# A change to a kernel

A Trainium2 kernel in Tile. Each change is traced through the code before it is run; then its result is given, and at the end why.

## The inputs

From the reference program:

~~~python
D_MODEL = 1024
BATCH = 1
SEQ = 256
DEPTH = 2
CHUNK = 64
Q_BLOCK = 128
EPS = 1e-6
MAX_OFFSET = 4096
HG_HEADS = 4
HG_DK = 128
HG_DV = 128
HG_WIDTH = HG_HEADS * HG_DV
MLA_HEADS = 8
MLA_NOPE = 64
MLA_ROPE = 32
MLA_V = 64
MLA_Q_LORA = 384
MLA_KV_LORA = 256
MLA_DQK = MLA_NOPE + MLA_ROPE
MLA_WIDTH = MLA_HEADS * MLA_V
ROPE_BASE = 10000.0
N_EXPERTS = 16
N_GROUPS = 4
EXPERTS_PER_GROUP = N_EXPERTS // N_GROUPS
TOPK_GROUPS = 1
TOP_K = 2
D_EXPERT = 512
IN_SIZES = (HG_HEADS * HG_DK,
            HG_HEADS * HG_DK,
            HG_HEADS * HG_DV,
            HG_WIDTH,
            MLA_Q_LORA,
            MLA_KV_LORA,
            MLA_ROPE,
            2 * D_MODEL)
IN_COLS = int(sum(IN_SIZES))
IN_SPLITS = tuple(int(v) for v in np.cumsum(IN_SIZES)[:-1])
GRID_W = 64
CTX_LEN = 256
N_MIXERS = 4
BLOCK = 128
WINDOW = 128
WIN_HEADS = 16
WIN_KV = 4
WIN_HD = 64
AX_HEADS = 8
AX_KV = 2
AX_HD = 128
ML_HEADS = 4
ML_DK = 128
ML_DV = 256
ML_CHUNK = 128
D_FF = 2816
def setup_inputs(seed=0):
    out = dict(first_inputs(seed))
    for name, value in second_inputs(seed + 1).items():
        if name != "x":
            out[name + "_2"] = value
    return out
def setup_inputs(seed=0):
    import zlib
    import numpy as np
    out = dict(_drawn_inputs(seed))
    spreads = {}
    factors = {'norm1_g': 3.889,
     'hg_lb_logits': 3.277,
     'hg_norm_g': 3.274,
     'q_norm_g': 3.676,
     'kv_norm_g': 5.863,
     'win_q_norm_2': 8.0,
     'win_k_norm_2': 8.0,
     'win_sink_2': 8.0}
    for name, (base, spread) in spreads.items():
        noise = np.random.default_rng([zlib.crc32(name.encode()), seed]).standard_normal(out[name].shape)
        drawn = base * np.exp(spread * noise) if base else spread * noise
        out[name] = jnp.asarray(drawn.astype(out[name].dtype))
    for name, factor in factors.items():
        out[name] = (out[name] * factor).astype(out[name].dtype)
    return out
~~~

## The kernel

This version passes the check below. Parts that the changes do not touch are left out, as marked.

~~~python
from contextlib import ExitStack, contextmanager, nullcontext
import numpy as np
import concourse.bass as bass
import concourse.tile as tile
from concourse import mybir
from concourse._compat import with_exitstack
F32 = mybir.dt.float32
F32R = mybir.dt.float32r
BF = mybir.dt.bfloat16
I32 = mybir.dt.int32
AF = mybir.ActivationFunctionType
OP = mybir.AluOpType
# ... lines 13 to 16 left out
KD = D // 128
EPS = 1e-6
NE = 16
SL = 64
# ... lines 21 to 35 left out
def _tables(which):
# ... lines 37 to 43 left out
        at = sum(x.shape[1] for x in parts)
# ... lines 45 to 58 left out
        same = p[:, None] // m == p[None, :] // m
# ... lines 60 to 63 left out
    put("slots", np.broadcast_to(1 + np.arange(SL), (128, SL)))
# ... lines 65 to 87 left out
def tile_kernel(ctx, tc, A, out, dbg=None, stop=None):
    nc = tc.nc
    uid = [0]
    def nm(p="t"):
        uid[0] += 1
        return f"{p}_{uid[0]}"
    def pool(name, bufs=1, space=None, es=ctx, side=None):
        kw = dict(name=name, bufs=bufs)
# ... lines 96 to 99 left out
        return es.enter_context(tc.tile_pool(reuse_waits="tile", **kw))
# ... lines 101 to 104 left out
    ring = pool("ring", bufs=6)
# ... lines 106 to 110 left out
    def early(n):
        p = tc.cur_priority
        tc.cur_priority = p - n
        yield
# ... lines 115 to 152 left out
        at = 0
# ... lines 154 to 233 left out
    for b, at, v in ((0, SLOTS - 1, 0), (1, SLOTS - 1, 1), (1, SLOTS + 15, 2)):
# ... lines 235 to 325 left out
    def gain(key, part, gname, goff, name, v=0, t=None, half=None):
# ... lines 327 to 330 left out
        ks = slice(4 * hs[0], 4 * hs[-1] + 4)
        V.scalar_tensor_tensor(t[:, ks], mods[key].t[:, v, 8 * part:8 * part + 8][:, ks], 1.0, colr(gname, goff, KD)[:, ks], op0=OP.add,
# ... lines 333 to 358 left out
    def norm_stats(x, pp, sp, also):
# ... lines 360 to 365 left out
        r = sp.tile([128, T], F32, name=nm("rs"), tag="rs", bufs=1)
# ... lines 367 to 371 left out
    def norm_split(x, gn, sh, pp, sp, w, hh=None, hl=None, before=None, late=None, r=None):
# ... lines 373 to 395 left out
        else:
# ... lines 397 to 404 left out
            r1 = sp.tile([128, T], F32, name=nm("r1"), tag="r1", bufs=1)
            r = sp.tile([128, T], F32, name=nm("rs"), tag="rs", bufs=1)
# ... lines 407 to 436 left out
        r, at = [], 0
# ... lines 438 to 472 left out
    def token_mix(l):
        key = (0, l)
        with ExitStack() as es:
# ... lines 476 to 482 left out
            bufs = {"t1": 6, "z": 6, "t2": 4, "ad": 1, "mk": 1, "at": 2, "st3": 2, "kpe": 1, "rq": 1, "tb": 1, "sm": 4}
            class SP:
                def tile(self, shape, dt, name=None, tag=None, bufs=None, bufs_=bufs):
                    tag = {"sq": "t1", "rs": "t1", "adas": "ad", "s2": "t2", "p": "t2", "pT": "t2", "adar": "sm"}.get(tag, tag)
                    return (sq_ if tag in mixing else sp_).tile(shape, dt, name=name, tag=tag, bufs=bufs_[tag])
# ... lines 488 to 491 left out
            class PP:
                def tile(self, shape, dt, name=None, tag=None):
                    return pp.tile(shape, dt, name=name, tag=tag, bufs={"ps": 1, "ad": 1, "mm": 3, "lv": 2, "o": 1}[tag])
# ... lines 495 to 511 left out
            def first_mods():
                del todo[:4]
                t = ctile([128, KD], name="gn1_0")
                for half in range(2):
# ... lines 516 to 518 left out
                    yield half, gain(key, 1, "norm1_g", 0, None, t=t, half=half)
# ... lines 520 to 631 left out
            def recur(s):
                r = R[s]
                po = P.tile([128, 2, T], F32, name=nm("o"), tag="o")
                for i in range(2):
                    for t in range(2):
# ... lines 637 to 644 left out
                        at = sp.tile([128, 128], F32, name=nm("at"), tag="at")
# ... lines 646 to 653 left out
                        yield
# ... lines 655 to 756 left out
            def attend():
                for hb in range(4):
# ... lines 759 to 778 left out
                    yield
# ... lines 780 to 873 left out
                    V.tensor_copy(gainp[32 * b:32 * b + 32, v].rearrange("p (i q) -> p i q", i=2),
                                  tp2[0:32, 0:64].rearrange("p (q v i b) -> p v b i q", q=4, v=2, i=2)[:, v, b])
            V.tensor_tensor(wrg, wrt, experts.gn[:, :, None].to_broadcast([128, KD, NE]), OP.mult)
            for k in range(KD):
                PE.matmul(lg[:, 64:64 + NE], mod(key, 3, k).to_broadcast([128, 128]), wrt[:, k], start=(k == 0), stop=(k == KD - 1), skip_group_check=True)
            S.copy(logit0, lg[:, 64:64 + NE])
            for n in range(4):
                ps = dense2(P, split_w(load_w(A["w_out"][l], 0, 8, 256 * n, 256), hlp, 8), mga, 8)
                for e in range(2):
                    k = 2 * n + e
                    V.scalar_tensor_tensor(xT[:, k], ps[:, e], mod(key, 2, k), xT[:, k], op0=OP.mult, op1=OP.add)
                    squares(k)
                    for t in range(2):
                        PE.matmul(lg[:, NE * t:NE * t + NE], xT[:, k, 128 * t:128 * t + 128], wrg[:, k], start=False, stop=(k == KD - 1), skip_group_check=True)
                ada(f"o{n}")
            S.copy(lgs, lg[:, 0:2 * NE].rearrange("p (t e) -> p t e", t=2))
        dump(f"x_tm{l}", xT)
        return experts
    class Experts:
        def __init__(self, l):
            self.l, self.es, self.n = l, ExitStack(), 0
            self.order = [(0, 0, i) for i in range(4)]
            for e in range(1, NE):
                self.order += [(e, 0, i) for i in range(4)] + [(e - 1, 1, i) for i in range(2)]
            self.order += [(NE - 1, 1, i) for i in range(2)]
            self.issued = 0
            self.wts = {}
            self.ext = pool(nm("ringx"), 4, es=self.es)
        def early(self):
            rings.insert(0, self.ext)
            self.ahead(1)
            rings.remove(self.ext)
        def turns(self, es):
            widen(es, 6)
            rings.extend([self.ext] * 4)
            es.callback(lambda: [rings.remove(self.ext) for _ in range(4)])
        def spare(self):
            n = len(rings)
            for p in range(len(self.order) - 6, len(self.order)):
                if rings[p % n] is ring:
                    last = [x % n for x in range(len(self.order) - 6, len(self.order))]
                    i = next(i for i in range(n) if i not in last and rings[i] is not ring)
                    rings[p % n], rings[i] = rings[i], rings[p % n]
        def ahead(self, n):
            l = self.l
            while n > 0 and self.order:
                e, j, i = self.order.pop(0)
                self.n += 1
                if j and e == NE - 1:
                    w = wtile(4, 512)
                    for h in range(2):
                        nc.sync.dma_start(w[:, 2 * h:2 * h + 2],
                                          A["w_down"][l, e][256 * h:256 * h + 256, 512 * i:512 * i + 512].rearrange("(p k) n -> p k n", k=2))
                else:
                    w = load_runs(A["w_down"][l, e], 256 * i, 2) if j else load_runs(A["w_up" if i % 2 else "w_gate"][l, e], 512 * (i // 2), 4)
                self.wts.setdefault((e, j), []).append(w)
                n -= 1
    def moe(l, experts):
        key = (0, l)
        with ExitStack() as es:
            es.enter_context(experts.es)
            wts = experts.wts
            experts.turns(es)
            mp = pool("moe", 1, es=es)
            sp = pool("moes", 2, es=es)
            pp = pool("moep", 1, PSUM, es)
            def ps_(tag="gu", shape=(128, 512)):
                return pp.tile(list(shape), F32, name=nm("ps"), tag=tag, bufs={"gu": 2, "t": 1, "y": 1, "yT": 1}[tag])
            class PP:
                def tile(self, shape, dt, name=None, tag=None):
                    return ps_("gu")
            P = PP()
            xps = ps_("yT", (128, KD, T)).rearrange("p (t a) b -> p t (a b)", t=2)
            for k in range(KD):
                for t in range(2):
                    PE.transpose(xps[:, t, 128 * k:128 * k + 128], xT[:, k, 128 * t:128 * t + 128], ident)
            rt = mp.tile([128, 4, 2, NE], F32, name="rt")
            sc_, bi, cmb, pos = (rt[:, i] for i in range(4))
            for t in range(2):
                V.scalar_tensor_tensor(sc_[:, t], lgs[:, t], rtok[:, t:t + 1], logit0, op0=OP.mult, op1=OP.add)
            V.tensor_scalar(sc_, sc_, CLAMP, None, op0=OP.max)
            sigmoid_(sc_, sc_)
            V.tensor_tensor(bi, sc_, rbias[:, None, :].to_broadcast([128, 2, NE]), OP.add)
            be = sp.tile([128, 4, SL], F32, name=nm("be"), tag="heo", bufs=1).rearrange("p a b -> p (a b)")[:, 0:128].rearrange("p (n i j) -> p n i j", i=4, j=4)
            bg = mp.tile([128, 2, 4, 4], F32, name="bg")
            ws = mp.tile([128, 6, 8], F32, name="ws")
            pw6 = mp.tile([128, 8, 6], F32, name="pw6")
            mx = mp.tile([128, 2, 2], F32, name="mx")
            b4 = bi.rearrange("p t (g e) -> p (t g) e", e=4)
            g4 = ws[:, 4].rearrange("p (t g) -> p t g", t=2)
            def ahead(m, v):
                n = m.shape[1]
                V.tensor_tensor(m, v[:, :, :, None].to_broadcast([128, n, 4, 4]), v[:, :, None, :].to_broadcast([128, n, 4, 4]), OP.is_ge)
            def ahead_low(m, v):
                n = m.shape[1]
                for i in range(1, 4):
                    V.tensor_tensor(m[:, :, i, 0:i], v[:, :, i:i + 1].to_broadcast([128, n, i]), v[:, :, 0:i], OP.is_gt)
            ahead(be, b4)
            V.tensor_tensor(pw6[:, :, 0:3], b4[:, :, 0:3], b4[:, :, 1:4], OP.add)
            V.tensor_tensor(pw6[:, :, 3:5], b4[:, :, 0:2], b4[:, :, 2:4], OP.add)
            V.tensor_tensor(pw6[:, :, 5:6], b4[:, :, 0:1], b4[:, :, 3:4], OP.add)
            ahead_low(be, b4)
            V.tensor_reduce(ws[:, 4], pw6, axis=AX.X, op=OP.max)
            wins = ws[:, 0:4].rearrange("p i n -> p (i n)").rearrange("p (n e) -> p n e", e=4)
            V.tensor_reduce(wins, be, axis=AX.X, op=OP.add)
            ahead(bg, g4)
            V.tensor_scalar(wins, wins, 2.5, None, op0=OP.is_gt)
            ahead_low(bg, g4)
            gw = ws[:, 5].rearrange("p (t g) -> p t g", t=2)
            V.tensor_reduce(gw, bg, axis=AX.X, op=OP.add)
            V.tensor_scalar(gw, gw, 3.5, None, op0=OP.is_gt)
            mkb = mp.tile([128, 2, NE], BF, name="mkb")
            V.tensor_tensor(mkb.rearrange("p t (g e) -> p (t g) e", e=4), wins, ws[:, 5][:, :, None].to_broadcast([128, 8, 4]), OP.mult)
            pc = ps_("t")
            PE.matmul(pc[:, 0:16], trib, mkb[:, 0], start=True, stop=True, skip_group_check=True)
            PE.matmul(pc[:, 16:32], onesb, mkb[:, 0], start=False, stop=False, skip_group_check=True)
            PE.matmul(pc[:, 16:32], trib, mkb[:, 1], start=False, stop=True, skip_group_check=True)
            PE.matmul(pc[:, 32:48], onesb, mkb[:, 0], start=False, stop=False, skip_group_check=True)
            PE.matmul(pc[:, 32:48], onesb, mkb[:, 1], start=False, stop=True, skip_group_check=True)
            cnt = mp.tile([1, NE], I32, name="cnt")
            V.tensor_copy(cnt, pc[0:1, 32:48])
            V.scalar_tensor_tensor(pos, pc[:, 0:32].rearrange("p (t e) -> p t e", t=2), 1.0, mkb, op0=OP.add, op1=OP.mult)
            V.tensor_tensor(cmb, mkb, sc_, OP.mult)
            V.tensor_reduce(mx[:, 0], cmb, axis=AX.X, op=OP.add)
            V.reciprocal(mx[:, 1], mx[:, 0])
            V.tensor_tensor(cmb, cmb, mx[:, 1][:, :, None].to_broadcast([128, 2, NE]), OP.mult)
            dump(f"cmb{l}", cmb)
            ht = [mp.tile([128, 2, D], F32R, name=f"ht{i}") for i in range(2)]
            slots = C("slots")
            def rows(g):
                for t in range(2):
                    sl = slice(512 * g, 512 * g + 512)
                    x_ = xps[:, t, sl].rearrange("p (c k) -> p k c", k=4)
                    h_, l_ = [x[:, t, sl].rearrange("p (k c) -> p k c", k=4) for x in ht]
                    S.activation(h_, x_, AF.Copy, scale=rtok[:, t:t + 1])
                    V.scalar_tensor_tensor(l_, x_, rtok[:, t:t + 1], h_.bitcast(F32), op0=OP.mult, op1=OP.subtract)
            rows(0)
            tc.keep_in_program_order(S.preload_act_table_set("silu_and_others"))
            def gained(dst, ps, k0, n):
                for i in range(n):
                    k = k0 + i
                    if k % 2:
                        S.activation(dst[:, k], ps[:, i], AF.Identity, scale=gainp[:, 0, k:k + 1], bias=gainp[:, 1, k:k + 1])
                    else:
                        V.tensor_scalar(dst[:, k], ps[:, i], gainp[:, 0, k:k + 1], gainp[:, 1, k:k + 1], op0=OP.mult, op1=OP.add)
            def gather(dst, cols_, ks):
                for k0 in ks:
                    ps = ps_("gu")
                    for k in range(k0, k0 + 2):
                        for t in range(2):
                            for i in range(2):
                                PE.matmul(ps[:, (k - k0) * T:(k - k0) * T + T], ht[i][:, t, 128 * k:128 * k + 128], cols_(t),
                                          start=(k == k0 and t == 0 and i == 0), stop=(t == 1 and i == 1), skip_group_check=True)
                    gained(dst, ps.rearrange("p (k n) -> p k n", n=T), k0, 2)
            def scatter_tab(pg, e, pt, w, n=2):
                pw = sp.tile([128, 2, n, 128 // n], F32, name=nm("pw"), tag="pw", bufs=1)
                ps = ps_("t")
                for t in range(2):
                    V.tensor_scalar(pw[:, t], pg(t).bitcast(F32)[:, None, :].to_broadcast([128, n, 128 // n]), cmb[:, t, e:e + 1], None, op0=OP.mult)
                    PE.transpose(ps[:, 128 * t:128 * t + 128], pw[:, t].rearrange("p a b -> p (a b)"), ident)
                j = sp.tile([128, T], BF, name=nm("jk"), tag="jk", bufs=1)
                S.activation(j, ps[:, :T], AF.Copy, accum_out=w)
                V.tensor_scalar(pt, ps[:, :T], 0.0, None, op0=OP.is_gt)
            def gate_up(ps, xg, off, wg, wu, ks=range(KD)):
                for k in ks:
                    PE.matmul(ps[0:64], xg[:, k, off:off + SL], wg[k // 4][:, k % 4], start=(k == 0), stop=(k == KD - 1), skip_group_check=True)
                    m = PE.matmul(ps[64:128], xg[:, k, off:off + SL], wu[k // 4][:, k % 4], start=(k == 0), stop=(k == KD - 1), skip_group_check=True)
                return m
            def gate_up_few(ps, xg, off, wg, wu, ks=range(KD)):
                for k in ks:
                    for i, w in enumerate((wg, wu)):
                        for c in range(2):
                            r = 64 * i + 32 * c
                            m = PE.matmul(ps[r:r + 32, 0:256], xg[:, k, off:off + SL // 2], w[k // 4][:, k % 4, 256 * c:256 * c + 256],
                                          start=(k == 0), stop=(k == KD - 1), skip_group_check=True)
                return m
            def swiglu(ps, tag):
                n = ps.shape[1]
                x_ = sp.tile([128, 512], F32, name=nm("gx"), tag=tag, bufs=1)[64:128, 0:n]
# ... lines 1053 to 1055 left out
            def turn(x_, he):
                pt = ps_("t")
                for j in range(4):
                    PE.transpose(pt[:, SL * j:SL * j + SL], x_[:, 256 * (j // 2):256 * (j // 2) + 256].rearrange("p (c k) -> p k c", k=2)[:, j % 2],
                                 ident[64:128, 64:128])
                V.tensor_copy(he, pt[:, :4 * SL].rearrange("p (j s) -> p j s", j=4))
            def turn_few(x_, he, pad=False):
                if pad:
                    V.memset(he[:, :, SL // 2:], 0.0)
                pt = ps_("t")
                for j in range(2):
                    PE.transpose(pt[:, SL * j:SL * j + SL], x_.rearrange("p (c k) -> p k c", k=2)[:, j], ident[64:128, 64:128])
                V.tensor_copy(he[:, :, 0:SL // 2].rearrange("p (c j) s -> p j c s", c=2),
                              pt[:, :2 * SL].rearrange("p (j c s) -> p j c s", j=2, c=2))
            def cut(e, j, h):
                wd = wts[e, 1]
                return wd[h][:, j] if e == NE - 1 else wd[j // 2][:, j % 2, 512 * h:512 * h + 512]
            def down_mm(py, he, e, js):
                for j in js:
                    PE.matmul(py[0:64], he[:, j], cut(e, j, 0), start=(j == 0), stop=(j == 3), skip_group_check=True)
                    m = PE.matmul(py[64:128], he[:, j], cut(e, j, 1), start=(j == 0), stop=(j == 3), skip_group_check=True)
                return m.ins
            def weighted(py, w, y):
                S.activation(y[0], py, AF.Copy, scale=w)
                V.scalar_tensor_tensor(y[1], py, w, y[0].bitcast(F32), op0=OP.mult, op1=OP.subtract)
            def down(he, e, w, y, tag):
                py = ps_(tag)
                m = down_mm(py, he, e, range(4))
                weighted(py, w, y)
                yield m
            def down_few(he, e, w, y, tag):
                py = ps_(tag)
                for j in range(4):
                    for g in range(4):
                        m = PE.matmul(py[32 * g:32 * g + 32, 0:256], he[:, j, 0:SL // 2], cut(e, j, g // 2)[:, 256 * (g % 2):256 * (g % 2) + 256],
                                      start=(j == 0), stop=(j == 3), skip_group_check=True)
                    if j == 1:
                        yield m.ins
                S.activation(y[0], py[:, 0:256], AF.Copy, scale=w)
                V.scalar_tensor_tensor(y[1], py[:, 0:256], w, y[0].bitcast(F32), op0=OP.mult, op1=OP.subtract)
                yield m.ins
            def run(steps):
                for _ in steps:
                    pass
            def scatter(y, pt):
                for i in range(2):
                    for k in range(4):
                        for h in range(2):
                            r = slice(64 * h, 64 * h + 64)
                            PE.matmul(yT[:, 4 * h + k], y[i][r, 128 * k:128 * k + 128], pt[r], start=False, stop=False, skip_group_check=True)
            def scatter_few(y, pt):
                for i in range(2):
                    for k in range(2):
                        for q in range(4):
                            r = slice(32 * q, 32 * q + 32)
                            PE.matmul(yT[:, 2 * q + k], y[i][r, 128 * k:128 * k + 128], pt[r], start=False, stop=False, skip_group_check=True)
            def beyond(e, w, level):
                at = SL if level == 1 else SL * level - SL // 2
                last = at + SL >= T
                if not last:
                    tc.mark_branch_hint_location(f"over{l}_{e}_{level}", "LikelyTaken", [mybir.EngineType.PE])
                po = sp.tile([128, 2], F32, name=nm("po"), tag="po", bufs=1)
                pg = sp.tile([128, 2, 2 * SL], F32R, name=nm("pg"), tag="pgo", bufs=1)
                for t in range(2):
                    V.tensor_scalar(po[:, t:t + 1], pos[:, t, e:e + 1], float(-at), None, op0=OP.add)
                    for h in range(2):
                        V.tensor_scalar(pg[:, t, SL * h:SL * h + SL], slots, po[:, t:t + 1], None, op0=OP.is_equal)
                xr = sp.tile([128, 512], F32, name=nm("xr"), tag="gxo", bufs=1)
                for h in range(2):
                    ps = ps_("t" if h else "gu")
                    for t in range(2):
                        for i in range(2):
                            PE.matmul(ps, pg[:, t], ht[i][:, t, 512 * h:512 * h + 512], start=(t == 0 and i == 0),
                                      stop=(t == 1 and i == 1), skip_group_check=True)
                    (S.copy if h else V.tensor_copy)(xr[64 * h:64 * h + 64], ps[64 * h:64 * h + 64])
                yield
                ps = ps_("t")
                for j in range(4):
                    PE.transpose(ps[:, 128 * j:128 * j + 128], xr[:, 128 * j:128 * j + 128], ident)
                xo = sp.tile([128, KD, SL], F32, name=nm("xo"), tag="xo", bufs=1)
                for h in range(2):
                    for j in range(4):
                        gained(xo, ps[:, 128 * j + SL * h:128 * j + SL * h + SL][:, None], 4 * h + j, 1)
                ptl = sp.tile([128, T], F32R, name=nm("pto"), tag="pto", bufs=1)
                wc = sp.tile([128, 2], F32, name=nm("wc"), tag="wc", bufs=1)
                n = 4 if level == 1 else 2
                scatter_tab(lambda t: pg[:, t, 0:128 // n], e, ptl, wc[:, 1:2], n)
                yield
                ps = ps_("gu")
                m = (gate_up_few if level == 1 else gate_up)(ps, xo, 0, w[0], w[1])
                x_ = swiglu(ps[:, 0:256 if level == 1 else 512], "gxo")
                yield m.ins
                he = sp.tile([128, 4, SL], F32, name=nm("heo"), tag="heo", bufs=1)
                (turn_few if level == 1 else turn)(x_, he)
# ... lines 1150 to 1155 stand in the diff
                        run(beyond(e, w, level + 1))
            tabs = {}
            he = {}
            y_ = [mp.tile([128, 512], F32R, name=f"y{i}") for i in range(2)]
            def place(i):
                if i >= 0:
                    scatter(y_, tabs[i][0])
            lists = {}
            placed = [None]
            def places(g):
                lists[g] = mp.tile([128, 2, 4 * SL], F32R, name=nm("PG"), tag="PG", bufs=1)
                for t in range(2):
# ... lines 1168 to 1176 stand in the diff
                rows(1)
            features(0, range(0, KD, 2))
            for e in range(NE):
                g, j = divmod(e, 4)
                if j == 0:
                    _, counts = nc.values_load_multi_w_load_instructions(cnt[0:1, e:e + 4], min_val=0, max_val=T)
                if e == 4 and l:
                    experts.spare()
                experts.ahead(6 * e + 14 - experts.n)
                if l and e == NE - 1:
                    for f in win_loads:
                        rings.remove(ring)
                        rings.insert(0, ring)
                        win_raw.append(f())
                tc.mark_branch_hint_location(f"over{l}_{e}", "LikelyTaken", [mybir.EngineType.PE])
                w = (wts[e, 0][0::2], wts[e, 0][1::2])
                ps = ps_("gu")
                m = gate_up(ps, xgs[g], SL * j, w[0], w[1])
                if e == 0:
                    yT = ps_("yT", (128, KD, T))
                    with tc.issue_after(m.ins):
                        for i in range(4):
                            zero = chunkb[64:128]
                            PE.matmul(yT[:, 2 * i:2 * i + 2].rearrange("p a (b c) -> p (a b) c", c=128), zero, zero[:, None, :].to_broadcast([64, 4, 128]),
                                      start=True, stop=False, skip_group_check=True)
                x_ = swiglu(ps, "gx")
                tabs[e] = (mp.tile([128, T], F32R, name=nm("PT"), tag="PT", bufs=3), sp.tile([128, 1], F32, name=nm("w2"), tag="w2", bufs=3))
                scatter_tab(lambda t: lists[g][:, t, SL * j:SL * j + SL], e, *tabs[e])
                he[e] = mp.tile([128, 4, SL], F32, name=nm("he"), tag="he", bufs=2)
                py = ps_("y") if e else None
# ... lines 1207 to 1212 stand in the diff
                    second((0,))
                    next(more)
                    second((1,))
                    next(more)
                    turn(x_, he[e])
# ... lines 1218 to 1234 stand in the diff
                def sq():
                    nsq[0] ^= 1
                    return sp.tile([128, 512], F32, name=nm("sq"), tag="gxo" if nsq[0] else "gx", bufs=1)[:, 0:T]
                st = Stats(P, sq, True)
            pt, w = tabs[NE - 1]
            if l:
                mark = sp.tile([128, 1], F32, name=nm("mark"), tag="wp")
                with tc.issue_after(S.copy(mark, he[NE - 1][:, 0, 0:1]).ins):
                    exp_ln_tables()
                for t in range(2):
                    x2 = sp.tile([128, D], BF, name=nm("x2"), tag="gxo" if t else "gx", bufs=1)
                    rs = sp.tile([128, 2], F32, name=nm("rs"), tag="wc" if t else "po", bufs=1)
                    S.activation(x2, win_raw[t], AF.Square, accum_out=rs[:, 0:1])
                    rstd_of(rs[:, 0:1], D, rs[:, 1:2])
                    V.tensor_scalar(win_raw[t], win_raw[t], rs[:, 1:2], None, op0=OP.mult)
            for h in range(2):
                fs = slice(256 * h, 256 * h + 256)
                py = ps_("t" if h else "y")[:, 0:256]
                for j in range(4):
                    for q in range(2):
                        PE.matmul(py[64 * q:64 * q + 64], he[NE - 1][:, j], cut(NE - 1, j, h)[:, 256 * q:256 * q + 256], start=(j == 0), stop=(j == 3),
                                  skip_group_check=True)
                ev = S.activation(y_[0][:, fs], py, AF.Copy, scale=w)
                V.scalar_tensor_tensor(y_[1][:, fs], py, w, y_[0][:, fs].bitcast(F32), op0=OP.mult, op1=OP.subtract)
                for i in range(2):
                    for k in range(2):
                        for q in range(2):
                            r = slice(64 * q, 64 * q + 64)
                            m = PE.matmul(yT[:, 4 * h + 2 * q + k], y_[i][r, fs][:, 128 * k:128 * k + 128], pt[r], start=False, stop=False,
                                          skip_group_check=True)
                for k in range(4 * h, 4 * h + 4):
                    V.scalar_tensor_tensor(xT[:, k], yT[:, k], mod(key, 5, k), xT[:, k], op0=OP.mult, op1=OP.add)
            if l == 0:
                with tc.issue_after(ev.ins):
                    exp_ln_tables()
            if l == 0:
                with tc.issue_after(m.ins):
                    for k in range(KD):
                        st.add(k)
        dump(f"x_moe{l}", xT)
    win_loads = [lambda t=t: load_w(A["ctx_2"][0], 128 * t, 1, 0, D)[:, 0] for t in range(2)]
    win_loads += [lambda c=c: load_w(A["win_w_qkv_2"][0], 0, 8, c, 256) for c in (1024, 1280)]
    win_raw = []
    def win_attention(l, key):
        with ExitStack() as es:
            hlp = hlp2[0]
            wp = pool("wbig", 1, es=es)
            cst2 = wp.tile([128, _TABLES["tables2"].shape[1]], F32, name="cst2")
            nc.scalar.dma_start(cst2, A["tables2"])
            def C(name):
                a, n = _CONST_PARTS[name]
                return cst2[:, a:a + n]
            bandb = wp.tile([128, 2, 128], BF, name="bandb")
            V.tensor_copy(bandb, C("band").rearrange("p (a b) -> p a b", a=2))
            sp = pool("wsm", 2, es=es)
            pp = pool("wps", 1, PSUM, es)
            class PP:
                def tile(self, shape, dt, name=None, tag=None):
                    tag = {"ad": "ps"}.get(tag, tag)
                    return pp.tile(shape, dt, name=name, tag=tag, bufs={"ps": 3, "mm": 4, "o": 1}[tag])
            P = PP()
            hh, hl, ch, cl = (wide(t) for t in ("hh", "hl", "ch", "cl"))
            kh, kl = [wp.tile([128, 4, 2, T], F32R, name=n) for n in ("kh", "kl")]
            class Blocks:
                def __init__(self, tag):
                    self.t = [sp.tile([128, 2, T], F32, name=nm(tag), tag=tag, bufs=4) for _ in range(4)]
                def __getitem__(self, at):
                    return self.t[at[1] // 2][:, at[1] % 2]
            p0 = tc.cur_priority
            tc.cur_priority = p0 - EARLY
            cx = win_raw[:2]
            gc = gain(key, 1, "norm_mix_2", 8 * l, "gc", v=1)
            for k in range(0, KD, 2):
                ps = P.tile([128, 2, T], F32, name=nm("ps"), tag="ps")
                for i in range(2):
                    for t in range(2):
                        turned = PE.transpose(ps[:, i, 128 * t:128 * t + 128], cx[t][:, 128 * (k + i):128 * (k + i) + 128], ident)
                w_ = sp.tile([128, 2, T], F32, name=nm("cw"), tag="pTw", bufs=4)
                for i in range(2):
                    if k % 4 < CE:
# ... lines 1315 to 1347 left out
            wx = Blocks("pw")
# ... lines 1349 to 1358 left out
            def head_norm(ps, gcol, turn):
# ... lines 1360 to 1363 left out
                yield
# ... lines 1365 to 1376 left out
                yield x
            qs = [x.rearrange("p (a b) t -> p a b t", b=2) for x in (ch, cl)]
            def keys(c, a):
                x = head_norm(dense2(P, wk, a, 8), wnorm[:, 1:2], c == 0)
                next(x)
                yield
                x_ = next(x)
# ... lines 1384 to 1389 left out
                yield
            def queries(i, w):
                g, s = divmod(i, 2)
                x = head_norm(dense2(P, w, h, 8), wnorm[:, 0:1], True)
                next(x)
                yield
                x_ = next(x)
# ... lines 1397 to 1401 left out
                yield
# ... lines 1403 to 1405 left out
            next(k1)
            evac(vt[:, 2:4], dense_tok(P, wv, ch, cl))
            next(k1)
            k0 = keys(0, h)
            next(k0)
            w = wq(0)
            evac(vt[:, 0:2], dense_tok(P, wv, hh, hl))
            next(k0)
# ... lines 1414 to 1419 left out
            def step(u):
# ... lines 1421 to 1425 left out
                sm = sp.tile([128, 16], F32, name=nm("smw"), tag="smw", bufs=4)
# ... lines 1427 to 1434 left out
                p_ = [sp.tile([128, 512], F32, name=nm("pw"), tag="pw", bufs=4) for _ in range(2)]
# ... lines 1436 to 1442 left out
                for e in range(2):
# ... lines 1444 to 1450 left out
                    pT.append(sp.tile([128, 4, 128], F32, name=nm("pTw"), tag="pTw", bufs=4))
# ... lines 1452 to 1462 left out
            for i in range(4):
                q.append(queries(i, w))
                next(q[i])
                if i < 3:
                    w = wq(i + 1)
                if i:
                    next(q[i - 1])
# ... lines 1470 to 1472 left out
            next(q[3])
# ... lines 1474 to 1485 left out
    def ffn_first(l):
        for j in range(2):
            yield load_w(A["ffn_w_up_2"][l], 0, 8, FF * j, 256)
    def conv_first():
        for j in (1, 2):
            yield load_w(A["sc_w_in_2"][0], 0, 8, 1024 * j, 256)
# ... lines 1492 to 1508 left out
    def short_conv(l, key):
        with ExitStack() as es:
# ... lines 1511 to 1513 left out
            class PP:
                def tile(self, shape, dt, name=None, tag=None):
                    tag = {"ad": "ps"}.get(tag, tag)
                    return pp.tile(shape, dt, name=name, tag=tag, bufs={"ps": 2, "mm": 6}[tag])
# ... lines 1518 to 1540 left out
    def conv_ffn(l, key):
        with ExitStack() as es:
            widen(es, 2)
            more = pool("fhl", 3, es=es)
            turns = [hlp2[0]] * 12 + [more] * 3
            class HL:
                def tile(self, *a, **kw):
                    turns.append(turns.pop(0))
                    return turns[-1].tile(*a, **kw)
# ... lines 1550 to 1552 left out
            class PP:
                def tile(self, shape, dt, name=None, tag=None):
                    tag = {"ad": "ps"}.get(tag, tag)
                    return pp.tile(shape, dt, name=name, tag=tag, bufs={"ps": 1, "mm": 3, "yT": 4}[tag])
# ... lines 1557 to 1710 left out
~~~

## The check

Each version is built for the chip and then run in the instruction-level simulator with its race detector on. The run must end, and the outputs must be finite and agree with the reference within bounds. A version can fail by a data race, a semaphore race, a deadlock, NaN or inf, wrong values, a read of memory that it has not written, or a refusal by the build. The simulator fills memory that was never written with NaN and refuses most reads of bytes that still belong to an earlier tile. Tile gives a tile its slot at its first write; tiles of one tag take their slots in the order in which the code first writes them, while other ready work may be reordered; a deadlock over slots is found when the kernel is built. The race detector takes semaphore waits and drains, with what follows from them, as order. Queue order serves between TensorE's matmuls and transposes, except in the row-tile case below; on another engine it does not order a compute instruction's write after an earlier compute instruction's read, whatever the distance. It also counts as data races, when nothing orders them, two engines on one PSUM bank and 32-partition quadrant, reads included; two matmuls from different row tiles of one tiling mode into one bank and quadrant; and two Pool instructions in which different Q7 cores both read or both write the same 16 partitions, the cores being counted from each operand's start partition. A wait on an engine's compute instruction covers its earlier compute instructions. Most reads of SBUF or PSUM bytes last written under another tensor's name are refused, padding included.

## Change 1, to the kernel above

~~~diff
--- before.py
+++ after.py
@@ -1150,6 +1150,7 @@
                 y = [sp.tile([128, 256], F32R, name=nm("yo"), tag=f"yo{i}", bufs=1) for i in range(2)] if level == 1 else y_
                 for m in (down_few if level == 1 else down)(he, e, wc[:, 1:2], y, "gu"):
                     pass
+                yield m
                 (scatter_few if level == 1 else scatter)(y, ptl)
                 if not last:
                     with tc.If(counts[e % 4] > (at + SL // 2 if level == 1 else at + SL), label=f"over{l}_{e}_{level}"):
@@ -1168,9 +1169,10 @@
                     placed[0] = V.tensor_tensor(lists[g][:, t].rearrange("p (e s) -> p e s", s=SL), slots[:, None, :].to_broadcast([128, 4, SL]),
                                     pos[:, t, 4 * g:4 * g + 4, None].to_broadcast([128, 4, SL]), OP.is_equal).ins
             def features(g, ks):
-                if g not in xgs:
+                if ks and g not in xgs:
                     xgs[g] = mp.tile([128, KD, 4 * SL], F32, name=nm("xg"), tag="b8", bufs=2)
-                gather(xgs[g], lambda t: lists[g][:, t], ks)
+                if ks:
+                    gather(xgs[g], lambda t: lists[g][:, t], ks)
             xgs = {}
             places(0)
             with tc.issue_after(placed[0]):
@@ -1207,6 +1209,12 @@
                 def second(js):
                     if e:
                         down_mm(py, he[e - 1], e - 1, js)
+                fill = []
+                if g < 3 and j >= 2:
+                    if j == 2:
+                        places(g + 1)
+                        xgs[g + 1] = mp.tile([128, KD, 4 * SL], F32, name=nm("xg"), tag="b8", bufs=2)
+                    fill = [k for k in range(4 * j - 8, 4 * j - 4, 2)]
                 with tc.If(counts[j] > SL, label=f"over{l}_{e}") as longer:
                     more = beyond(e, w, 1)
                     place(e - 2)
@@ -1218,17 +1226,17 @@
                     second((2,))
                     next(more)
                     second((3,))
+                    features(g + 1, fill[:1])
+                    next(more)
+                    features(g + 1, fill[1:])
                     run(more)
                 with longer.Else():
                     place(e - 2)
                     turn(x_, he[e])
                     second(range(4))
+                    features(g + 1, fill)
                 if e:
                     weighted(py, tabs[e - 1][1], y_)
-                if g < 3 and j >= 2:
-                    if j == 2:
-                        places(g + 1)
-                    features(g + 1, range(4 * j - 8, 4 * j - 4, 2))
             place(NE - 2)
             if l == 0:
                 nsq = [0]
~~~

### Trace

1. Hunks in order.
- `beyond` gains `yield m` after the `down_few`/`down` loop and before the scatter.
- `features` skips its tile and its gather when `ks` is empty.
- Before the `tc.If` of expert e, for `g < 3 and j >= 2`, `fill` is built. At `j == 2`, `places(g + 1)` (tag `PG`) and the `xg` handle (tag `b8`) also move there.
- The If body gains `features(g + 1, fill[:1])`, one more `next(more)`, and `features(g + 1, fill[1:])`. These use PSUM tag `gu`.
- The Else body gains `features(g + 1, fill)`, and the old block after `weighted` goes away.

2. Generator count. `beyond(e, w, 1)` now yields after the `xr` copies, after `scatter_tab`, after gate/up and swiglu, and after the down product. The printed body calls `next(more)` twice before `turn(x_, he[e])`, once after `second((2,))`, and once after the first `features`. That makes four calls for four yields, and `run(more)` then does the scatter and the nested If. `down_few` ends with `yield m.ins`, so `m` is bound, and `down` yields too. Nested levels go through `run`, which ignores the extra yield. No StopIteration arises.

3. Coverage of k. At j = 2, `range(0, 4, 2)` gives [0, 2]; at j = 3, `range(4, 8, 2)` gives [4, 6]. `gather` handles k0 and k0+1, so all eight columns of `xgs[g + 1]` are written in the If path ([0], then [2]) and in the Else path ([0, 2]). For j = 0 or 1, and for g = 3, `fill` is [], so neither the tile line nor `gather` runs and `xgs[4]` is never looked up. The values match the old code. `features(0, range(0, KD, 2))` has a truthy range, so it still allocates.

4. Is the `xg` tile safe when it is first written in a branch? Its handle is made before the If, and both branches write it, as they do `he[e]`. `b8` has two slots: at e = 6, `xgs[2]` needs the slot of `xgs[0]`, whose last reader is `gate_up` at e = 3. That read is issued well before.

5. PSUM `gu` in the If. `ps` of the expert is read by `swiglu` before the branch. In the branch come beyond's `gu` for `xr`, then the gate/up `gu`, then the gather `gu` (features k0 = 0), the down `gu`, and the gather `gu` (k0 = 2). Each is evacuated by instructions written right after its matmuls, and two slots serve this order. The banks total yT 4, gu 2, t 1, y 1, which is 8, unchanged.

6. `PG` has `bufs=1`: `lists[g] = mp.tile([128, 2, 4 * SL], F32R, name=nm("PG"), tag="PG", bufs=1)`. Who still reads `lists[g]` when `lists[g + 1]` is first written?
- Readers of `lists[0]` are the gathers of `features(0, ...)` and, for each e of 0 to 3, `scatter_tab(lambda t: lists[g][:, t, SL * j:SL * j + SL], e, *tabs[e])`.
- At e = 2 this line stands before `places(1)`.
- At e = 3 it reads `lists[0][:, t, 192:256]`, and in program order this comes after `places(1)`, both before and after the change.

So the first write of `lists[1]` must wait until the e = 3 read of `lists[0]` is done.

7. How does the old order meet that? There, `places(1)` followed the If/Else of e = 2, and the e = 3 `scatter_tab` preceded the If of e = 3. Both lay in the same stretch between two conditionals. The e = 3 `V.tensor_scalar(pw[:, t], ...)` needs `lists[0]`, `cmb`, the `pw` slot (its earlier users lie in e = 2) and the `t` bank for the transposes. It needs neither `lists[1]` nor a `gu` slot. The scheduler can therefore run it while `places(1)` waits for its slot; then `lists[0]` is released, `places(1)` writes, the gather proceeds, and gate/up of e = 3 takes its later `gu` slots. `PT` with three slots needs `tabs[0]`, whose reader `place(0)` was in the e = 2 branch. The chain has no cycle.

8. The new order for e = 2, g = 0, j = 2:
- `places(1)` stands before `tc.If(counts[2] > SL)`.
- Both branches call `features(1, ...)`, whose matmuls read `lists[1][:, t]`. The conditional is scheduled as one unit, so the whole unit needs `places(1)` first.
- `places(1)` needs the only `PG` slot, held by `lists[0]` until the `scatter_tab` of e = 3 has read it.

Can the e = 3 `scatter_tab` be lifted over the conditional of e = 2? Its `pw` tile has `tag="pw", bufs=1`. Inside the If of e = 2, `beyond` calls `scatter_tab(lambda t: pg[:, t, 0:128 // n], ...)`, which writes an earlier `pw` tile. Tiles of one tag are first written in code order, so e = 3's `pw` comes after the branch's `pw`, and so after the unit. That `pw` write is the very instruction that reads `lists[0]`, so nothing else can release the slot.

9. The cycle: conditional(e = 2) waits for `places(1)`; `places(1)` waits for the release of `lists[0]`; that release waits for the `pw` write of e = 3; that write waits for conditional(e = 2) because of tag order. No run-time count enters, since both bodies are built and both read `lists[1]`. It is met in the first layer at e = 2.

10. Could `lists[0]` in `scatter_tab(3)` resolve to another tile? `g, j = divmod(3, 4)` gives g = 0, j = 3, the lambda is called at once inside `scatter_tab`, and `lists[0]` is never reassigned. Each group has its own handle and `bufs=1` is explicit, so the cycle stays.

11. Remaining places. The unseen lines of the If body do not touch the `PG` order. `placed[0]` is only used for `issue_after` at the start. With the added `yield m`, the ordering of `y` writes before the scatter is unchanged. No operand changes engine or memory: gather still writes PSUM by TensorE and is evacuated by Scalar and Vector.

12. Weighing. Counts, coverage, `b8` and `gu` come out sound. The single-slot `PG` tag, with a reader of the old list left beyond the conditional that now needs the new list, gives a slot cycle on every schedule. The forecast is a deadlock found at build, ahead of any run.

Verdict before the run: it deadlocks (chance of passing: 4 in 100).

### Result

The version deadlocked.

~~~text
DeadlockException: Deadlock detected!
Tile PG_734_4550 (needed by I-4551, InstTensorTensor from kernel.py::1169) is waiting for a slot of tag 'PG' of pool 'moe' (bufs=1); all of that tag's slots are held by PG_535_3403.
Tile w_812_5091 (needed by I-5092, InstDMACopy from kernel.py::133) is waiting for a slot of tag 'w' of pool 'ringx_531' (bufs=6); all of that tag's slots are held by w_547_3508, w_548_3510, w_549_3512, w_550_3514, w_632_3997, w_633_3999.
Tile w_903_5715 (needed by I-5716, InstDMACopy from kernel.py::133) is waiting for a slot of tag 'w' of pool 'ringx_413' (bufs=4); all of that tag's slots are held by w_634_4001, w_635_4003, w_636_4005, w_637_4007.
Tile w_907_5723 (needed by I-5724, InstDMACopy from kernel.py::133) is waiting for a slot of tag 'w' of pool 'ring' (bufs=6); all of that tag's slots are held by w_719_4504, w_720_4506, w_721_4508, w_722_4510, w_723_4512, w_724_4514.
If the tiles on a line above must be live at the same time, raise bufs= for their tag or give some of them another tag.
  line 1715, in kernel: with tile.TileContext(nc) as tc:
~~~

## Trying a fix

Step 9 found this cycle. The message's PG_734_4550, needed at line 1169, is `lists[1]`; PG_535_3403 is `lists[0]`, kept for the `scatter_tab` of e = 3. The w lines follow from it. Building that mask from `slots` and `pos` removes the late reader without another slot.

~~~diff
--- before.py
+++ after.py
@@ -1030,5 +1030,9 @@
                 ps = ps_("t")
                 for t in range(2):
-                    V.tensor_scalar(pw[:, t], pg(t).bitcast(F32)[:, None, :].to_broadcast([128, n, 128 // n]), cmb[:, t, e:e + 1], None, op0=OP.mult)
+                    if pg is None:
+                        V.tensor_scalar(pw[:, t], slots[:, None, :].to_broadcast([128, n, 128 // n]), pos[:, t, e:e + 1], cmb[:, t, e:e + 1],
+                                        op0=OP.is_equal, op1=OP.mult)
+                    else:
+                        V.tensor_scalar(pw[:, t], pg(t).bitcast(F32)[:, None, :].to_broadcast([128, n, 128 // n]), cmb[:, t, e:e + 1], None, op0=OP.mult)
                     PE.transpose(ps[:, 128 * t:128 * t + 128], pw[:, t].rearrange("p a b -> p (a b)"), ident)
                 j = sp.tile([128, T], BF, name=nm("jk"), tag="jk", bufs=1)
@@ -1204,5 +1208,5 @@
                 x_ = swiglu(ps, "gx")
                 tabs[e] = (mp.tile([128, T], F32R, name=nm("PT"), tag="PT", bufs=3), sp.tile([128, 1], F32, name=nm("w2"), tag="w2", bufs=3))
-                scatter_tab(lambda t: lists[g][:, t, SL * j:SL * j + SL], e, *tabs[e])
+                scatter_tab(None, e, *tabs[e])
                 he[e] = mp.tile([128, 4, SL], F32, name=nm("he"), tag="he", bufs=2)
                 py = ps_("y") if e else None
~~~

Only the gathers now read `lists[g]`, and all of them precede `places(g + 1)`, so the single `PG` slot can come free for `places(g + 1)` before the conditional that follows it. The mask is the same comparison times `cmb`, with two F32 pointer scalars and no new tile. With n = 2 the 64 slots match the shape. The remaining risk is a fault hidden so far in the gathers inside the branches, such as over `gu` or `b8`; the recount finds none. Chance of passing: 84 in 100.

The patched version passed the check.

The run confirms that taking the `scatter_tab` reader off `lists[g]` removes the cycle with one `PG` slot, for the check; the patched version was not run on a chip. It does not test the `pw` link alone. The patch cures the fault and keeps the whole change. It gives up no overlap that the code shows, only the reuse of the stored mask, and no other call to `scatter_tab` reads `lists`.

## Why change 1 failed

Two builder rules decide the case: tiles of one tag are first written in code order, and an `If` is scheduled as one unit. The single slot is in the code. Before the change, `places` and `features` stood after the conditional, so the `scatter_tab` of e = 3 could run first and free the slot.

On a chip. The build stops while the instructions are being ordered, so no program exists and nothing reaches a chip.

The trace in hindsight. The forecast was right and reached the real cause. Steps 6, 8 and 9 decided it.

Step 11 is false in "The unseen lines of the If body": the kernel listing and the diff together print all of the body's own lines, and of the helpers that it calls only `swiglu` has lines left out. Recounted and sound: four `next(more)` calls for four yields, `fill` of [0, 2] and [4, 6], and 4 + 2 + 1 + 1 = 8 banks.

The failing run settles that `PG` is short of a slot, and the patched version that the `scatter_tab` reader was needed for the cycle. Neither shows the `pw` link by itself, which rests on tag order. The trace named no second fault, and the patched version showed none.

To carry over. When a tile's first write is moved ahead of a conditional whose branches read it, list the readers of the tiles that hold the slots of its tag (here one). If every slot has such a reader after the conditional, check whether a tag order (here `pw`) or a need for something a branch produces keeps those readers there; if so, no slot can come free.
